# A change to a kernel

A Trainium2 kernel in raw Bass for eight cores. Each change is traced through the code before it is run; then its result is given, and at the end why.

## The reference

~~~python
import jax, jax.numpy as jnp
from jax import lax
import numpy as np
D_MODEL = 1024
BATCH = 8
SEQ = 2048
DEPTH = 1
DEC_BATCH = 128
DEC_SEQ = 1
PAST_LEN = 16384
PAGE_SIZE = 128
N_META = 16
POOL_WIDTH = D_MODEL // 2
POOL_WINDOWS = (2, 4, 8, 16)
POOL_GROUPS = len(POOL_WINDOWS)
POOL_GROUP = POOL_WIDTH // POOL_GROUPS
POOL_MAXW = max(POOL_WINDOWS)
POOL_BUF = POOL_MAXW - 1
HG_HEADS = 4
HG_WIDTH = D_MODEL // 2
HG_DK = 128
HG_DV = HG_WIDTH // HG_HEADS
HG_KTOT = HG_HEADS * HG_DK
HG_CHUNK = 64
D_FF = 4 * D_MODEL
EPS = 1e-6
SPLITS = (POOL_WIDTH, HG_KTOT, HG_KTOT, HG_WIDTH, HG_WIDTH, D_MODEL, D_MODEL)
N_IN = sum(SPLITS)
kernel_name = 'hybrid_pool_hgrn2_meta_decoder_step'
def _rmsnorm(x, g):
    xf = x.astype(jnp.float32)
    y = xf * lax.rsqrt(jnp.mean(xf * xf, axis=-1, keepdims=True) + EPS) * g.astype(jnp.float32)
    return y.astype(x.dtype)
def _pool_mix(u, pos):
    L = u.shape[1]
    cs = jnp.pad(jnp.cumsum(u, axis=1), ((0, 0), (POOL_MAXW, 0), (0, 0)))
    outs = []
    for gi, w in enumerate(POOL_WINDOWS):
        sl = slice(gi * POOL_GROUP, (gi + 1) * POOL_GROUP)
        wsum = cs[:, POOL_MAXW:, sl] - cs[:, POOL_MAXW - w:POOL_MAXW - w + L, sl]
        cnt = jnp.minimum(pos + 1, w).astype(jnp.float32)
        outs.append(wsum / cnt[None, :, None])
    return jnp.concatenate(outs, axis=-1) - u
def _hgrn_chunk(S0, q, k, v, g):
    C = q.shape[1]
    G = jnp.cumsum(g, axis=1)
    causal = jnp.tril(jnp.ones((C, C), dtype=bool))[None, :, :, None, None]
    diff = G[:, :, None] - G[:, None, :]
    decay = jnp.exp(jnp.where(causal, diff, -jnp.inf))
    A = jnp.einsum('bthk,btshk,bshk->bhts', q, decay, k)
    o = jnp.einsum('bhts,bshv->bthv', A, v) + jnp.einsum('bthk,bhkv->bthv', q * jnp.exp(G), S0)
    G_last = G[:, -1]
    S = jnp.exp(G_last)[..., None] * S0 + jnp.einsum('bshk,bshv->bhkv', k * jnp.exp(G_last[:, None] - G), v)
    return S, o
def _hgrn_scan(S0, q, k, v, g):
    B, L = q.shape[:2]
    n = L // HG_CHUNK
    def blk(a):
        return a.reshape(B, n, HG_CHUNK, *a.shape[2:]).swapaxes(0, 1)
    def step(S, inp):
        return _hgrn_chunk(S, *inp)
    S, o = lax.scan(step, S0, (blk(q), blk(k), blk(v), blk(g)))
    return S, o.swapaxes(0, 1).reshape(B, L, *o.shape[3:])
def _layer(x, pool_prev, S0, start_pos, prompt, lb, g_mix, w_in, w_pool, pool_scale,
           g_onorm, w_a, w_b, w_out, g_mlp, w_up, w_down):
    B, L, _ = x.shape
    f32 = jnp.float32
    h = _rmsnorm(x, g_mix)
    z = h @ w_in
    offs = [int(o) for o in np.cumsum(SPLITS)[:-1]]
    u, q, f, v, og, ga, gb = jnp.split(z, offs, axis=-1)
    u32 = u.astype(f32)
    if pool_prev is None:
        u_cat = u32
        pos = start_pos + jnp.arange(L)
    else:
        u_cat = jnp.concatenate([pool_prev.astype(f32), u32], axis=1)
        pos = start_pos - POOL_BUF + jnp.arange(POOL_BUF + L)
    pooled = _pool_mix(u_cat, pos)[:, -L:].reshape(B, L, POOL_GROUPS, POOL_GROUP)
    new_pool = u_cat[:, -POOL_BUF:].astype(x.dtype)
    ya = jnp.einsum('blgc,gcd->blgd', pooled, w_pool.astype(f32)).reshape(B, L, POOL_WIDTH)
    ya = (ya * pool_scale.astype(f32)).astype(x.dtype) @ w_a
    qh = jax.nn.silu(q.astype(f32)).reshape(B, L, HG_HEADS, HG_DK)
    fg = lb + (1.0 - lb) * jax.nn.sigmoid(f.astype(f32))
    kh = (1.0 - fg).reshape(B, L, HG_HEADS, HG_DK)
    gh = jnp.log(fg).reshape(B, L, HG_HEADS, HG_DK)
    vh = v.astype(f32).reshape(B, L, HG_HEADS, HG_DV)
    S0 = S0.astype(f32)
    if prompt:
        S, o_meta = _hgrn_chunk(S0, qh[:, :N_META], kh[:, :N_META], vh[:, :N_META], gh[:, :N_META])
        S, o_real = _hgrn_scan(S, qh[:, N_META:], kh[:, N_META:], vh[:, N_META:], gh[:, N_META:])
        o = jnp.concatenate([o_meta, o_real], axis=1)
    else:
        S, o = _hgrn_chunk(S0, qh, kh, vh, gh)
    o = _rmsnorm(o, g_onorm) * jax.nn.silu(og.astype(f32)).reshape(B, L, HG_HEADS, HG_DV)
    yb = o.reshape(B, L, HG_WIDTH).astype(x.dtype) @ w_b
    m = jax.nn.sigmoid(ga) * ya + jax.nn.sigmoid(gb) * yb
    x = x + m @ w_out
    h2 = _rmsnorm(x, g_mlp)
    x = x + jnp.square(jax.nn.relu(h2 @ w_up)) @ w_down
    return x, new_pool, S.astype(x.dtype)
def setup_inputs(seed: int = 0) -> dict:
    key = jax.random.key(seed)
    ks = jax.random.split(key, 20)
    nrm = jax.random.normal
    f32 = jnp.float32
    return {
        'x_prompt': nrm(ks[0], (BATCH, SEQ, D_MODEL), f32),
        'x_sample': nrm(ks[1], (DEC_BATCH, DEC_SEQ, D_MODEL), f32),
        'state_pool': nrm(ks[2], (DEPTH, DEC_BATCH, POOL_BUF, POOL_WIDTH), f32) * 0.5,
        'state_hgrn': nrm(ks[3], (DEPTH, DEC_BATCH, HG_HEADS, HG_DK, HG_DV), f32) * 0.5,
        'meta_tokens': nrm(ks[4], (N_META, D_MODEL), f32),
        'g_mix': 1.0 + 0.02 * nrm(ks[5], (DEPTH, D_MODEL), f32),
        'w_in': nrm(ks[6], (DEPTH, D_MODEL, N_IN), f32) * D_MODEL ** -0.5,
        'w_pool': nrm(ks[7], (DEPTH, POOL_GROUPS, POOL_GROUP, POOL_GROUP), f32) * POOL_GROUP ** -0.5,
        'pool_scale': 1.0 + 0.02 * nrm(ks[8], (DEPTH, POOL_WIDTH), f32),
        'hgrn_lb_logits': 0.5 * nrm(ks[9], (DEPTH + 1, HG_KTOT), f32),
        'g_onorm': 1.0 + 0.02 * nrm(ks[10], (DEPTH, HG_DV), f32),
        'w_a': nrm(ks[11], (DEPTH, POOL_WIDTH, D_MODEL), f32) * POOL_WIDTH ** -0.5,
        'w_b': nrm(ks[12], (DEPTH, HG_WIDTH, D_MODEL), f32) * HG_WIDTH ** -0.5,
        'w_out': nrm(ks[13], (DEPTH, D_MODEL, D_MODEL), f32) * D_MODEL ** -0.5,
        'g_mlp': 1.0 + 0.02 * nrm(ks[14], (DEPTH, D_MODEL), f32),
        'w_up': nrm(ks[15], (DEPTH, D_MODEL, D_FF), f32) * D_MODEL ** -0.5,
        'w_down': nrm(ks[16], (DEPTH, D_FF, D_MODEL), f32) * D_FF ** -0.5,
        'g_final': 1.0 + 0.02 * nrm(ks[17], (D_MODEL,), f32),
    }
def reference(x_prompt, x_sample, state_pool, state_hgrn, meta_tokens, g_mix, w_in, w_pool,
              pool_scale, hgrn_lb_logits, g_onorm, w_a, w_b, w_out, g_mlp, w_up, w_down, g_final):
    B = x_prompt.shape[0]
    lb_all = jnp.cumsum(jax.nn.softmax(hgrn_lb_logits.astype(jnp.float32), axis=0), axis=0)
    meta = jnp.broadcast_to(meta_tokens[None].astype(x_prompt.dtype), (B, N_META, D_MODEL))
    xp = jnp.concatenate([meta, x_prompt], axis=1)
    xs = x_sample
    pool_p, hgrn_p, pool_s, hgrn_s = [], [], [], []
    for l in range(DEPTH):
        params = (lb_all[l], g_mix[l], w_in[l], w_pool[l], pool_scale[l], g_onorm[l],
                  w_a[l], w_b[l], w_out[l], g_mlp[l], w_up[l], w_down[l])
        S_init = jnp.zeros((B, HG_HEADS, HG_DK, HG_DV), jnp.float32)
        xp, pp, sp = _layer(xp, None, S_init, 0, True, *params)
        xs, ps, ss = _layer(xs, state_pool[l], state_hgrn[l], PAST_LEN, False, *params)
        pool_p.append(pp)
        hgrn_p.append(sp)
        pool_s.append(ps)
        hgrn_s.append(ss)
    y_prompt = _rmsnorm(xp, g_final)[:, N_META:]
    y_sample = _rmsnorm(xs, g_final)
    new_pool_prompt = jnp.stack(pool_p)
    new_hgrn_prompt = jnp.stack(hgrn_p)
    new_pool_sample = jnp.stack(pool_s)
    new_hgrn_sample = jnp.stack(hgrn_s)
    return (y_prompt, y_sample, new_pool_prompt, new_hgrn_prompt, new_pool_sample, new_hgrn_sample)
~~~

## The kernel

This version passes the check below. Parts that the changes do not touch are left out, as marked.

~~~python
from contextlib import ExitStack
import numpy as np
import concourse.bass as bass
import concourse.mybir as mybir
from concourse.bass_utils import run_bass_kernel_spmd
F32 = mybir.dt.float32
BF16 = mybir.dt.bfloat16
U32 = mybir.dt.uint32
AF = mybir.ActivationFunctionType
ALU = mybir.AluOpType
AXX = mybir.AxisListType.X
EPS = 1e-6
# ... lines 13 to 20 left out
SEMAPHORES = (
# ... lines 22 to 26 left out
    "const", "xn0", "hT", "hB", "scan", "dlt", "kt", "qt", "v_", "sgate", "pstep", "pooled", "hist", "plc", "us_", "plS", "Ev", "AT", "Tst",
# ... lines 28 to 66 left out
def build_program():
# ... lines 68 to 95 left out
    with ExitStack() as es:
        arena = es.enter_context(nc.sbuf_tensor("arena", [128, TOTAL // 2], BF16))
        ps = es.enter_context(nc.psum_tensor("ps", [128, 8, 512], F32))
# ... lines 99 to 144 left out
        ident_b = keep(128, BF16)
# ... lines 146 to 173 left out
        qt = view(o_qt, 4 * 544, BF16).rearrange("p (h n) -> p h n", h=4)
        o_kt = take(4 * 1088)
        kt = view(o_kt, 4 * 544, BF16).rearrange("p (h n) -> p h n", h=4)
# ... lines 177 to 233 left out
        psT = ps[:, 7, :].bitcast(BF16).rearrange("p (k n) -> p k n", k=8)
# ... lines 235 to 287 left out
        def _(h):
            def xt(g, t):
# ... lines 290 to 301 left out
                for k in range(8):
                    i = h.transpose(out=o[:, k, 0:rows], in_=src[0:rows, k * 128:(k + 1) * 128], identity=ident_b[0:rows, 0:rows])
                i.then_inc(S["x_tr"], 1)
            def xt_next(g, t):
# ... lines 306 to 310 left out
                for k in range(8):
                    i = h.transpose(out=o[:, k, :], in_=xn[t % 2][:, k * 128:(k + 1) * 128], identity=ident_b)
# ... lines 313 to 382 left out
                    h.wait_ge(Sw["v"], 16)
                tokens(("v", g, t), wblk[SLOT["v"]], g, t, S["v_mm"], S["v_"], ti(g, t))
            def og_unit(g, t):
                if g == 0 and t == 0:
                    h.wait_ge(Sw["og"], 16)
                tokens(("og", g, t), wblk[SLOT["og"]], g, t, S["og_mm"], S["sog"], ti(g, t))
            def ya_unit(g, m):
                b, free = banks.one(("ya", g, m), S["ya"], gi(g, m))
                for f in free:
                    h.wait_ge(*f)
                if m == 0:
                    h.wait_ge(S["pooled"], ci(g, 3))
                    if g == 0:
                        h.wait_ge(S["fold"], 4)
                        h.wait_ge(S["foldA"], 4)
                for c in range(4):
                    i = h.matmul(ps[:, b, :], lhsT=wa[:, c, m * 128:(m + 1) * 128], rhs=poolT[:, c, 0:512], start=(c == 0), stop=(c == 3))
                i.then_inc(S["ya_mm"], 1)
            def yb_unit(g, m):
                b, free = banks.one(("yb", g, m), S["t2"], gi(g, m))
                for f in free:
                    h.wait_ge(*f)
                if m == 0:
                    h.wait_ge(S["obT"], bti(4 * g + 3))
                    if g == 0:
                        h.wait_ge(S["foldb"], 1)
                for c in range(4):
                    i = h.matmul(ps[:, b, :], lhsT=wb[:, c, m * 128:(m + 1) * 128], rhs=obT[:, c, 0:512], start=(c == 0), stop=(c == 3))
                i.then_inc(S["yb_mm"], 1)
            def ya_samples():
                b = 6
                h.wait_ge(S["Tst"], 17)
                h.wait_ge(S["plS"], 4)
                for m in range(8):
                    for c in range(4):
                        i = h.matmul(ps[:, b, 16 * m:16 * m + 16], lhsT=wa[:, c, m * 128:(m + 1) * 128], rhs=pool_s[:, c, :], start=(c == 0), stop=(c == 3))
                i.then_inc(S["ya_mm"], 1)
            def yb_samples():
                b = 7
                h.wait_ge(S["ktT"], kti(15))
                h.wait_ge(S["obT"], bti(16))
                for m in range(8):
                    for c in range(4):
                        i = h.matmul(ps[:, b, 16 * m:16 * m + 16], lhsT=wb[:, c, m * 128:(m + 1) * 128], rhs=obT[:, c, 512:528], start=(c == 0), stop=(c == 3))
                i.then_inc(S["yb_mm"], 1)
            def o_samples(half):
                if half == 0:
                    h.wait_ge(S["mrg"], 33)
                for i2 in range(2):
                    for j in range(4):
                        k = 4 * i2 + j
                        i = h.matmul(ps[quart(j), 6 + half, :], lhsT=mT[:, k, 512:528], rhs=wo[:, k, half * 512:(half + 1) * 512], start=(i2 == 0), stop=(i2 == 1))
                i.then_inc(S["o_mm"], 1)
            def o_unit(g, t, half):
                rows = 128
                b, free = banks.one(("o", g, t, half), S["oadd"], gi(g, 2 * t + half))
                for f in free:
                    h.wait_ge(*f)
                if g == 0 and t == 0 and half == 0:
                    h.wait_ge(S["wo_in"], 16)
                for k in range(8):
                    if t == 0 and half == 0:
                        h.wait_ge(S["mrg"], gi(g, k))
                    i = h.matmul(ps[0:rows, b, :], lhsT=mT[:, k, 128 * t:128 * t + rows], rhs=wo[:, k, half * 512:(half + 1) * 512], start=(k == 0), stop=(k == 7))
                i.then_inc(S["o_mm"], 1)
            def o_first():
                to = []
                for half in range(2):
                    b, free = banks.one(("o", 3, 0, half), S["oadd"], gi(3, half))
                    to.append(b)
                    for f in free:
                        h.wait_ge(*f)
                for ks in (range(6), range(6, 8)):
                    for half in range(2):
                        for k in ks:
                            if half == 0:
                                h.wait_ge(S["mrg"], gi(3, k))
                            i = h.matmul(ps[:, to[half], :], lhsT=mT[:, k, 0:128], rhs=wo[:, k, half * 512:(half + 1) * 512], start=(k == 0), stop=(k == 7))
                        if ks[0]:
                            i.then_inc(S["o_mm"], 1)
# ... lines 463 to 469 stand in the diff
                h.wait_ge(S["v_"], 5)
                for k in range(4):
                    i = h.matmul(pU[:, k, :], lhsT=ktT[1][0:32, k, :], rhs=v_sp[0:32, k * 128:(k + 1) * 128], start=True, stop=True)
                i.then_inc(S["U_mm"], 1)
            def r_a(g, t):
                k = 4 * g + t
                c = 32 + 128 * t
                h.wait_ge(S["kt"], ci(g, 3))
                h.wait_ge(S["ktT"], kti(k) - 1)
                for n in range(4):
                    i = h.transpose(out=psT[:, n, :], in_=kt[:, n, c:c + 128], identity=ident_b)
                i.then_inc(S["kt_tr"], 1)
                h.wait_ge(S["qt"], ci(g, 3))
                if k < 2:
                    h.wait_ge(*banks.freed[4 + k])
                if k >= 2:
# ... lines 486 to 493 stand in the diff
                c = 32 + 128 * t
                h.wait_ge(S["ktT"], kti(k))
                h.wait_ge(S["v_"], ti(g, t))
                h.wait_ge(S["Tst"], k + 1)
                if k == 8:
                    h.wait_ge(S["sosT"], 1)
                if k == 12:
                    h.wait_ge(S["sosT"], 2)
                for n in range(4):
                    i = h.matmul(pU[:, n, :], lhsT=ktT[k % 2][:, n, :], rhs=v[:, t, n * 128:(n + 1) * 128], start=True, stop=True)
                i.then_inc(S["U_mm"], 1)
                h.wait_ge(S["AT"], k + 1)
                if k >= 2:
                    h.wait_ge(S["ob"], obi(k - 2))
                for n in range(4):
                    h.matmul(pO(k)[:, n, :], lhsT=AT[k % 2][:, n, :], rhs=v[:, t, n * 128:(n + 1) * 128], start=(n == 0), stop=False)
                h.wait_ge(S["Smb"], k + 1)
                for n in range(4):
                    i = h.matmul(pO(k)[:, n, :], lhsT=qt[:, n, c:c + 128], rhs=Smb[k % 2][:, n, :], start=False, stop=(n == 3))
                i.then_inc(S["O_mm"], 1)
            def r_p(k):
                rows = 128 if k < 16 else 16
                h.wait_ge(S["ob"], obi(k))
                b, free = banks.one(("obT", k), S["obT"], bti(k))
                for f in free:
                    h.wait_ge(*f)
                o = ps[:, b, :].bitcast(BF16).rearrange("p (k n) -> p k n", k=8)
                for n in range(4):
                    i = h.transpose(out=o[:, n, 0:rows], in_=ob[k % 2][0:rows, n * 128:(n + 1) * 128], identity=ident_b[0:rows, 0:rows])
                i.then_inc(S["ob_tr"], 1)
            def rows_out(src, n):
                b, free = banks.one(("row", n), S["row"], n + 1)
                for f in free:
                    h.wait_ge(*f)
                if n == 0:
                    h.wait_ge(S["us_"], 4)
                else:
                    h.wait_ge(S["hist"], 16)
                for k in range(4):
                    i = h.transpose(out=ps[0:16, b, k * 128:(k + 1) * 128], in_=src[:, k, :], identity=ident_f)
                i.then_inc(S["row_tr"], 1)
            def sample_pool():
                b, free = banks.one("spool", S["plc"], 1)
                for f in free:
                    h.wait_ge(*f)
                h.wait_ge(S["st_in"], 32)
                h.wait_ge(S["pk_in"], 16)
                for gg in range(4):
                    for j in range(2):
                        i = h.matmul(ps[lane(gg), b, j * 128:j * 128 + 128], lhsT=pk[0:120, 256:288], rhs=stp_sb[0:120, j, gg * 128:(gg + 1) * 128], start=True, stop=True)
                i.then_inc(S["pool_mm"], 1)
            def sample_pool_turned():
                b, free = banks.one("spoolT", S["plS"], 4)
                for f in free:
                    h.wait_ge(*f)
                h.wait_ge(S["plc"], 1)
                for j in range(2):
                    i = h.transpose(out=ps[:, b, j * 128:j * 128 + 128], in_=plc[:, j * 128:j * 128 + 128], identity=ident_f)
                i.then_inc(S["pool_mm"], 1)
            def fold_wa(gg):
                if gg == 0:
                    h.wait_ge(S["wa_in"], 16)
                    h.wait_ge(S["fold1"], 4)
                for half in range(2):
                    b, free = banks.one(("fold", gg, half), S["foldA" if half else "fold"], gg + 1)
                    for f in free:
                        h.wait_ge(*f)
                    h.matmul(ps[:, b, :], lhsT=wpb[:, gg * 128:(gg + 1) * 128], rhs=wa[:, gg, half * 512:(half + 1) * 512], start=True, stop=True).then_inc(S["fold_mm"], 1)
            def sample_o(b):
                h.wait_ge(S["scast"], b + 1)
                if b % 8 == 0:
                    h.wait_ge(S["ob"], obi(4 * (1 + b // 8) + 3))
                for n in range(4):
                    i = h.matmul(ps[:, 5, n * 16 + b:n * 16 + b + 1], lhsT=scast[b % 2][:, n * 128:(n + 1) * 128], rhs=sq[:, n, b:b + 1], start=True, stop=True)
                i.then_inc(S["so_mm"], 1)
            def sample_rows():
                b = 4
                h.wait_ge(S["ob"], obi(14))
                h.wait_ge(S["sosT"], 2)
                for n in range(4):
                    i = h.transpose(out=ps[0:16, b, n * 128:(n + 1) * 128], in_=osT[:, n, :], identity=ident_f)
# ... lines 575 to 763 left out
            def up_samples_turned():
# ... lines 765 to 769 left out
                for a in range(2):
                    for s in range(4):
                        i = h.transpose(out=o[:, a, s, :], in_=u2s[:, a, 128 * s:128 * s + 128], identity=ident_b)
# ... lines 773 to 822 left out
        def _(h):
# ... lines 824 to 850 left out
            def f_ev(g, m):
                h.wait_ge(S["f_mm"], ci(g, m))
                if g > 0:
                    h.wait_ge(S["qt"], ci(g - 1, m))
# ... lines 855 to 864 left out
            def ln(g, m):
                c = 16 if g == 0 else 32
                h.wait_ge(S["sf_"], ci(g, m))
                if m >= 2:
                    h.wait_ge(S["kt"], ci(g, m - 2))
# ... lines 870 to 894 left out
            def q_ev(g, m):
                h.wait_ge(S["q_mm"], ci(g, m))
                h.wait_ge(S["kt"], ci(g, m))
# ... lines 898 to 929 left out
            def gb_ev(g, m):
# ... lines 931 to 933 left out
                else:
                    h.wait_ge(S["kt"], ci(g, 3))
# ... lines 936 to 939 left out
            def ktT_ev(k):
# ... lines 941 to 944 left out
                h.activation(out=ktT[k % 2][0:rows], in_=psT[0:rows, 0:4, :], func=AF.Copy).then_inc(S["ktT"], 1)
# ... lines 946 to 969 left out
            def row_ev(n):
                h.wait_ge(S["row_tr"], n + 1)
                if n == 0:
                    h.wait_ge(S["qt"], 4)
                else:
                    h.wait_ge(S["qt"], 16)
# ... lines 976 to 1229 left out
        def _(h):
# ... lines 1231 to 1293 left out
            def k_(g, m):
# ... lines 1295 to 1300 left out
                h.scalar_tensor_tensor(out=kt[:, m, c:544], in0=T1[m][:, c:544], scalar=oml[:, m:m + 1], in1=T2[m % 2][:, c:544], op0=ALU.mult, op1=ALU.mult).then_inc(S["kt"], 1)
            def q_(g, m):
# ... lines 1303 to 1308 left out
                h.tensor_tensor(out=qt[:, m, 32:544], in0=q32[m][:, 32:544], in1=T3[m][:, 32:544], op=ALU.mult).then_inc(S["qt"], 1)
# ... lines 1310 to 1332 left out
            def A_ev(k):
# ... lines 1334 to 1336 left out
                pA = pO(k)
                h.copy_predicated(out=AT[k % 2], mask=tri.bitcast(U32).unsqueeze(1).to_broadcast([128, 4, 128]), data=pA).then_inc(S["AT"], 1)
# ... lines 1339 to 1504 left out
            h.memset(kt[:, :, 0:16], 0.0)
# ... lines 1506 to 1512 left out
            h.tensor_copy(out=ident_b, in_=ident_f)
# ... lines 1514 to 1887 left out
        def _(h):
# ... lines 1889 to 1934 left out
            def load_s0(b):
                if b % 8 == 0:
                    h.wait_ge(S["qt"], ci(1 + b // 8, 3))
# ... lines 1938 to 2119 left out
~~~

## The check

Each version is built for the chip and then run in the instruction-level simulator with its race detector on. The run must end, and the outputs must be finite and agree with the reference within bounds. A version can fail by a data race, a semaphore race, a deadlock, NaN or inf, wrong values, a read of memory that it has not written, or a refusal by the build. The simulator fills memory that was never written with NaN and refuses most reads of bytes that still belong to an earlier tile.

## Change 1, to the kernel above

~~~diff
--- before.py
+++ after.py
@@ -463,7 +463,7 @@
             def meta_keys():
                 h.wait_ge(S["kt"], 4)
                 for k in range(4):
-                    i = h.transpose(out=psT[0:32, k, :], in_=kt[:, k, 0:32], identity=ident_b)
+                    i = h.transpose(out=psT[:, k, :], in_=kt[:, k, 0:128], identity=ident_b)
                 i.then_inc(S["kt_tr"], 1)
             def meta_state():
                 h.wait_ge(S["ktT"], 1)
@@ -486,8 +486,7 @@
                     h.wait_ge(S["ob"], obi(k - 2))
                 pA = pO(k)
                 for n in range(4):
-                    h.matmul(pA[0:64, n, :], lhsT=kt[:, n, c:c + 64], rhs=qt[:, n, c:c + 128], start=True, stop=True)
-                    i = h.matmul(pA[64:128, n, 64:128], lhsT=kt[:, n, c + 64:c + 128], rhs=qt[:, n, c + 64:c + 128], start=True, stop=True)
+                    i = h.matmul(pA[:, n, :], lhsT=kt[:, n, c:c + 128], rhs=qt[:, n, c:c + 128], start=True, stop=True)
                 i.then_inc(S["A_mm"], 1)
             def r_o(g, t):
                 k = 4 * g + t
~~~

### Trace

1. Hunk 1, `meta_keys`: the four transposes read `kt[:, k, 0:128]` instead of `kt[:, k, 0:32]` and write all 128 partitions of `psT` (bank 7 viewed as bf16); the increment of `kt_tr` stays. Hunk 2, `r_a`: two matmuls per head, `pA[0:64, n, :]` and `pA[64:128, n, 64:128]`, become one into `pA[:, n, :]`; `A_mm` is still incremented once, on the last head's matmul. No wait is added or removed.

2. Shapes in hunk 1. `in_` is [128, 128], `identity=ident_b` is 128 wide, and the output is [128, 128] bf16. Four slices of 256 bytes cover bytes 0 to 1023 of one 2 KiB bank. `r_a` uses the same shape with `psT[:, n, :]`, so the operand is legal.

3. Are columns 32 to 127 of `kt` written before the read? `h.memset(kt[:, :, 0:16], 0.0)` fills 0 to 15. `k_` writes `kt[:, m, c:544]` and increments `kt`. The line setting `c` there is left out, but the old read already needed columns 16 to 31, and `ln` uses 16 for group 0. After `h.wait_ge(S["kt"], 4)` all four heads of group 0 are present through column 543. The read stays inside the 544-column row.

4. Can the next writer overtake the wider read? The next group's `k_` overwrites column 32 onward, and its waits are left out. `r_a(0, 0)` reads columns 32 to 159 later on the same TensorE queue. The Trainium skill's TensorE page says that matmuls start and end in program order, so protection of that later `r_a` read covers the earlier transposes too.

5. Does writing partitions 32 to 127 of bank 7 meet another user? The old transposes already filled quadrant 0 in every column that they use. `ktT_ev` for the meta step ends with `in_=psT[0:rows, 0:4, :]`, and `r_a(0, 0)` waits `ktT >= kti(0) - 1` before rewriting the bank. A reader confined to the upper quadrants at this time is not shown; the printed sample users of bank 7 come later. Extra rows go no further: `meta_state` takes `ktT[1][0:32, k, :]`.

6. Hunk 2 by hand. For t=0, `c` is 32, so lhsT is columns 32 to 159 and rhs the same. For t=1 it is 160 to 287; for t=3 it is 416 to 543. Output is 128 by 128 fp32 per head, and four heads fill exactly 2 KiB, one bank. Both operands span the columns already read by the two removed halves together.

7. Accumulation state: each head uses `start=True, stop=True`. By the PSUM page this clears bits over the whole bank and written quadrants but leaves data. Heads 0 to 2 keep their finished values, and no later matmul in the A phase adds to them. `r_o` then starts its own group with `start=(n == 0)`, after `AT >= k + 1`, so the cleared bits make heads 1 to 3 overwrite.

8. Ordering of the new quarter, rows 64 to 127 by columns 0 to 63. For k=0 and 1 the code waits `banks.freed[4 + k]`; for k=2 and k=15 it waits `ob >= obi(k - 2)`. For k >= 2 that wait covers the bank's use by step `k - 2`; the removed halves together already wrote this bank in all four quadrants behind the same unchanged waits, and `A_ev` reads it after the matmuls that increment `A_mm`. The old `copy_predicated` operand already spanned this quarter.

9. Do the new values reach the result? They have s at least 64 and t at most 63, hence s above t. `copy_predicated` with `tri` copies only where the mask holds, and a causal mask excludes that quarter. The mask's construction is left out; a quarter that held stale numbers in passing code cannot have been selected.

10. Could the new products overflow? The gap s minus t now reaches 127 instead of 63, and the product grows as exp(G_t - G_s). With lb near 0.1, a channel averages about -0.66 per step, so the exponent can come near 84 or more, against an fp32 limit near 88.7. The lines that scale or clamp T2 and T3 are left out, so this cannot be settled. An inf there would be discarded by predication rather than multiplied.

11. Weighing: data is written, ordering holds and counts match. The riskiest new access is the acausal quarter of `pA`; `copy_predicated` with `tri` closes it for values, while its possible overflow in PSUM stays the residual risk. No certain fault appears in printed lines, so the forecast is a pass.

Verdict before the run: it passes the check (chance of passing: 66 in 100).

### Result

The version produced NaN or inf.

~~~text
NonfiniteError: ps has 5 nonfinite elements, 0.00762939453125%
~~~

## Why change 1 failed

Another version passed the same check. Against the failing version:

~~~diff
--- before.py
+++ after.py
@@ -486,7 +486,8 @@
                     h.wait_ge(S["ob"], obi(k - 2))
                 pA = pO(k)
                 for n in range(4):
-                    i = h.matmul(pA[:, n, :], lhsT=kt[:, n, c:c + 128], rhs=qt[:, n, c:c + 128], start=True, stop=True)
+                    h.matmul(pA[0:65, n, 0:64], lhsT=kt[:, n, c:c + 65], rhs=qt[:, n, c:c + 64], start=True, stop=True)
+                    i = h.matmul(pA[:, n, 64:128], lhsT=kt[:, n, c:c + 128], rhs=qt[:, n, c + 64:c + 128], start=True, stop=True)
                 i.then_inc(S["A_mm"], 1)
             def r_o(g, t):
                 k = 4 * g + t
~~~

The rule that decides comes from the check: finite outputs are not enough, because the check lists "NaN or inf" as a failure of its own, and the message names `ps`, the PSUM tensor, not an output. The single matmul `lhsT=kt[:, n, c:c + 128]`, `rhs=qt[:, n, c:c + 128]` also forms rows s = 64 to 127 against columns t = 0 to 63. There the decay factor is exp(G_t - G_s) with s above t, so it grows, over gaps up to 127 steps. By the reference, a channel with lb near 0.1 loses about 0.66 per step: 127 × 0.66 is about 84, and fluctuation can carry a few sums past the fp32 limit near 88.7. The message's share fits: 5 / 65536 = 0.00762939453125%, and 128 × 4 × 128 = 65536, the size of `pA`. The access is likely the read in `A_ev`, `data=pA`; the message does not name it.

The old split reached a gap of 63. The repair's `pA[0:65, n, 0:64]` reaches 64, and `pA[:, n, 64:128]` reaches 63, so exponents stay near 42. That removes the large products.

On a chip harm is unlikely (not run): `copy_predicated` under `tri` drops that quarter, and the later `start=(n == 0)` in `r_o` clears the written bits, so, by the PSUM page, the bank is overwritten, not added to.

The trace in hindsight. Step 10 found the cause, then closed it wrongly: "An inf there would be discarded by predication rather than multiplied." Discarding protects the output. The check also fails on inf met on the way, and `data=pA` hands `A_ev` the entire bank, masked or not. The step's own estimate, "near 84 or more, against an fp32 limit near 88.7", left under five units of exponent for fluctuation in such a channel. The passing code's choice to stop at `pA[0:64, n, :]` and `pA[64:128, n, 64:128]` halves the longest gap, from 127 to 63, which was a printed sign that the quarter may be avoided for range: the split saves no TensorE time, since its two matmuls stream 128 + 64 columns per head where one streams 128.

Step 11 is right that the mask "closes it for values" and names the overflow as "the residual risk", but it still forecasts a pass, as if an inf that stays in PSUM could not fail the check. Step 9 holds for selection only: stale finite numbers in that quarter are harmless to the check, new infinite ones are not. The closures of hunk 1 in steps 2 to 5 are consistent with the passing version, which keeps that hunk.

To carry over. When a change makes a matmul compute masked, acausal entries of a decay product, bound the largest exponent over the new gap, and treat an inf in PSUM as a failure of this check even if a predicated copy would discard it.
